# A change to a kernel

A Trainium2 kernel in Tile for eight cores. Each change is traced through the code before it is run; then its result is given, and at the end why.

## The inputs

From the reference program:

~~~python
D_MODEL = 1024
BATCH = 1
SEQ = 512
DEPTH = 1
CHUNK = 64
Q_BLOCK = 128
PLE_DIM = 256
EPS = 1e-6
NEG_INF = -1e30
MLA_HEADS = 8
MLA_Q_RANK = 256
MLA_KV_RANK = 128
MLA_NOPE = 64
MLA_ROPE = 32
MLA_QK = MLA_NOPE + MLA_ROPE
MLA_V = 64
ROPE_THETA = 10000.0
DIFF_HEADS = 4
DIFF_QK = 64
DIFF_V = 2 * DIFF_QK
MIX_WIDTH = MLA_HEADS * MLA_V + DIFF_HEADS * DIFF_V
NUM_BUCKETS = 32
MAX_DISTANCE = 1024
D_FF = 2816
CONV_WIDTH = 3
OFF_Q_LAT = 0
OFF_KV_LAT = OFF_Q_LAT + MLA_Q_RANK
OFF_K_ROPE = OFF_KV_LAT + MLA_KV_RANK
OFF_DIFF_Q = OFF_K_ROPE + MLA_ROPE
OFF_DIFF_K = OFF_DIFF_Q + DIFF_HEADS * 2 * DIFF_QK
OFF_DIFF_V = OFF_DIFF_K + DIFF_HEADS * 2 * DIFF_QK
IN_COLS = OFF_DIFF_V + DIFF_HEADS * DIFF_V
kernel_name = 'hybrid_mla_diffattn_convffn_ple'
~~~

The reference program's inputs, by name, type and shape, before any split over the cores:

~~~text
x: bfloat16 [1, 512, 1024]
p: bfloat16 [1, 1, 512, 256]
attn_norm_g: bfloat16 [1, 1024]
w_in: bfloat16 [1, 1024, 1952]
q_lat_norm_g: bfloat16 [1, 256]
w_uq: bfloat16 [1, 256, 768]
kv_lat_norm_g: bfloat16 [1, 128]
w_ukv: bfloat16 [1, 128, 1024]
mla_q_norm_g: bfloat16 [1, 96]
mla_k_norm_g: bfloat16 [1, 96]
diff_q_norm_g: bfloat16 [1, 64]
diff_k_norm_g: bfloat16 [1, 64]
lambda_q1: bfloat16 [1, 64]
lambda_k1: bfloat16 [1, 64]
lambda_q2: bfloat16 [1, 64]
lambda_k2: bfloat16 [1, 64]
diff_out_norm_g: bfloat16 [1, 128]
rel_bias: bfloat16 [32, 4]
w_out: bfloat16 [1, 1024, 1024]
ffn_norm_g: bfloat16 [1, 1024]
w_gate: bfloat16 [1, 1024, 2816]
w_up: bfloat16 [1, 1024, 2816]
conv_w: bfloat16 [1, 3, 2816]
conv_b: bfloat16 [1, 2816]
w_down: bfloat16 [1, 2816, 1024]
ple_norm_g: bfloat16 [1, 1024]
w_ple_gate: bfloat16 [1, 1024, 1024]
w_ple_proj: bfloat16 [1, 256, 1024]
~~~

## The kernel

This version passes the check below.

~~~python
import math
import numpy as np
import concourse.bass as bass
from concourse import mybir
from concourse.libnrt import PhysicalAddress
from concourse.replica_groups import get_dma_mask_from_physical, logical_to_physical_core_id
G8 = [list(range(8))]
BF = mybir.dt.bfloat16
F32 = mybir.dt.float32
F16 = mybir.dt.float16
A = mybir.ActivationFunctionType
O = mybir.AluOpType
X = mybir.AxisListType.X
AX = ("core_a", "core_b", "hbm")
PAIR = ("core_a", "core_b")
EPS = 1e-6
SY = mybir.DependencyInfo(mybir.DependencyClass.Sync, mybir.DependencyReason.DATA)
NS = mybir.DependencyInfo(mybir.DependencyClass.NoSync, mybir.DependencyReason.DATA)
NEG = -1e30
LAM_INIT = 0.2
BW = 736
XS = 1.0 / 16
def input_shard_spec():
    return {
        "p": (None, None, AX, None),
        "w_uq": (None, None, PAIR),
        "w_ukv": (None, None, PAIR),
        "rel_bias": (None, PAIR),
        "w_gate": (None, None, AX),
        "w_up": (None, None, AX),
        "conv_w": (None, None, AX),
        "conv_b": (None, AX),
        "w_down": (None, AX, None),
    }
def _bucket(rel):
    nb, me = 16, 8
    n = np.abs(rel)
    nf = np.maximum(n, 1).astype(np.float32)
    large = me + (np.log(nf / np.float32(me)) / np.float32(math.log(1024 / me)) * np.float32(nb - me)).astype(np.int32)
    large = np.minimum(large, nb - 1)
    return (rel > 0).astype(np.int32) * nb + np.where(n < me, n, large)
def _consts():
    ident = np.eye(128, dtype=np.float32)
    anti = ident[::-1].copy()
    i = np.arange(128)
    pair = (i[:, None] % 64 == i[None, :] % 64).astype(np.float32)
    blk = (i[:, None] // 64 == i[None, :] // 64).astype(np.float32)
    mask = np.zeros((128, 256), np.float32)
    for pp in range(128):
        mask[pp, (4 - pp // 32) * 64:] = NEG
    inv = np.float32(10000.0) ** (-np.arange(16, dtype=np.float32) / np.float32(16))
    def cs(pos):
        ang = pos.astype(np.float32)[..., None] * inv
        c, s = np.cos(ang), np.sin(ang)
        return np.concatenate([c, c, -s, s], axis=-1).astype(np.float32)
    kt = cs(np.arange(512).reshape(4, 128).T).reshape(128, 256)
    qt = []
    for par in range(2):
        qpos = np.stack([256 * u + 64 * (i // 32) + 32 * par + i % 32 for u in range(2)], axis=1)
        qt.append(cs(qpos).reshape(128, 128))
    oh = np.zeros((2, 32, BW), np.float32)
    for par in range(2):
        rel = np.arange(BW) - 479 - 32 * par
        ok = np.abs(rel) <= 511
        oh[par, _bucket(np.clip(rel, -511, 511)), np.arange(BW)] = ok
    bf = np.concatenate([anti, blk, mask], axis=1)
    return ident, bf, pair, kt, np.stack(qt), oh
def kernel(tc, ins, outs):
    import contextlib
    import ml_dtypes
    nc = tc.nc
    v, s, g, pe, sp = nc.vector, nc.scalar, nc.gpsimd, nc.tensor, nc.sync
    c_id, c_bf, c_pair, c_kt, c_qt, c_oh = _consts()
    bf16 = ml_dtypes.bfloat16
    c_id = nc.inline_tensor(c_id.astype(bf16), name="c_id")
    c_bf = nc.inline_tensor(c_bf.astype(bf16), name="c_bf")
    c_pair = nc.inline_tensor(c_pair, name="c_pair")
    c_kt = nc.inline_tensor(c_kt, name="c_kt")
    c_qt = nc.inline_tensor(c_qt, name="c_qt")
    c_oh = nc.inline_tensor(c_oh.astype(bf16), name="c_oh")
    s.preload_act_table_set("natural_log_exp_and_others")
    with contextlib.ExitStack() as st:
        W = st.enter_context(tc.sbuf_pool(name="w", bufs=1))
        R2 = st.enter_context(tc.sbuf_pool(name="rot", bufs=3))
        PS = st.enter_context(tc.psum_pool(name="ps", bufs=1))
        def nosync(a, b):
            tc.add_manual_dep(a.ins, b.ins.name, NS, reason="order")
        def T(name, shape, dt=BF, tag=None):
            return W.tile(shape, dt, name=name, tag=tag or name)
        def bank(name, slot, dt=F32):
            return PS.tile([128, 512 if dt == F32 else 1024], dt, name=name, tag="bank%d" % slot)
        def warm(n, slot, after=None, N=512):
            w = bank("warm", slot)
            with tc.high_priority(offset=-3000):
                for _ in range(n):
                    m_ = pe.matmul(w[:, 0:N], lhsT=wz[:, 0:128], rhs=wz[:, 0:N], start=True, stop=True)
                    if after is not None:
                        nosync(m_, after)
        x2d = ins["x"][0]
        w_in = ins["w_in"][0].rearrange("(k p) c -> p k c", p=128)
        identt = T("ident", [128, 128])
        sp.dma_start(out=identt[:], in_=c_id[:])
        ident = identt[:]
        x_sb = [T("x_sb%d" % t, [128, 1024], tag="A%d" % t) for t in range(4)]
        for t in range(2):
            sp.dma_start(out=x_sb[t][:], in_=x2d[128 * t:128 * t + 128, :])
        vp1 = T("vp1", [8, 128])
        s.dma_start(out=vp1[:], in_=ins["attn_norm_g"][0].rearrange("(k p) -> k p", p=128))
        pid = sp.partition_id()
        par = sp.snap(pid & 1)
        hj = sp.snap((pid >> 1) & 3)
        for t in range(2, 4):
            sp.dma_start(out=x_sb[t][:], in_=x2d[128 * t:128 * t + 128, :])
        def rows(name, n):
            return ins[name][0].rearrange("(k p) -> k p", p=128) if n > 1 else ins[name][0].unsqueeze(0)
        vp2 = T("vp2", [6, 128])
        g.dma_start(out=vp2[0:2, :], in_=rows("q_lat_norm_g", 2))
        g.dma_start(out=vp2[2:3, :], in_=rows("kv_lat_norm_g", 1))
        rb = T("rb", [32, 1])
        g.dma_start(out=rb[:], in_=ins["rel_bias"][:, :])
        g.dma_start(out=vp2[3:4, :], in_=rows("diff_out_norm_g", 1))
        g.dma_start(out=vp2[4:5, :].rearrange("p (h d) -> p h d", h=2), in_=ins["diff_q_norm_g"][0:1, :].unsqueeze(1).to_broadcast([1, 2, 64]))
        g.dma_start(out=vp2[5:6, :].rearrange("p (h d) -> p h d", h=2), in_=ins["diff_k_norm_g"][0:1, :].unsqueeze(1).to_broadcast([1, 2, 64]))
        ohs = T("ohs", [32, BW])
        sp.dma_start(out=ohs[:], in_=c_oh[bass.ds(par, 1)].rearrange("a b c -> (a b) c"))
        w_lat = [T("w_lat%d" % h, [128, 4, 416]) for h in range(2)]
        wv = T("wv", [128, 8, 128])
        wk = T("wk", [128, 8, 128])
        wq = T("wq", [128, 8, 128])
        for h in range(2):
            sp.dma_start(out=w_lat[h][:], in_=w_in[:, 4 * h:4 * h + 4, 0:416])
        w_ukv = T("w_ukv", [128, 256])
        w_uq = T("w_uq", [128, 2, 192])
        sp.dma_start(out=w_ukv[:], in_=ins["w_ukv"][0])
        sp.dma_start(out=w_uq[:], in_=ins["w_uq"][0].rearrange("(k p) c -> p k c", p=128))
        ktab = T("ktab", [128, 256], F32)
        sp.dma_start(out=ktab[:], in_=c_kt[:])
        qtab = T("qtab", [128, 128], F32)
        sp.dma_start(out=qtab[:], in_=c_qt[bass.ds(par, 1)].rearrange("a p c -> (a p) c"))
        sp.dma_start(out=wk[:], in_=w_in[:, :, bass.ds(hj * 128 + 928, 128)])
        gq = T("gq", [128, 96])
        gk = T("gk", [128, 96])
        g.dma_start(out=gk[:], in_=ins["mla_k_norm_g"][0].partition_broadcast(128))
        g.dma_start(out=gq[:], in_=ins["mla_q_norm_g"][0].partition_broadcast(128))
        wz = T("wz", [128, 512])
        v.memset(wz[:], 0.0)
        epsb = T("epsb", [128, 1], F32)
        v.memset(epsb[:], EPS)
        epsx = T("epsx", [128, 1], F32)
        v.memset(epsx[:], EPS * XS * XS)
        scb = T("scb", [128, 2], F32)
        v.memset(scb[:, 0:1], -0.5 * math.log(96.0))
        v.memset(scb[:, 1:2], -0.5 * math.log(64.0))
        ones = T("ones", [128, 2])
        v.memset(ones[:, 0:1], 1.0)
        v.memset(ones[:, 1:2], 0.5)
        onef = T("onef", [1, 1], F32)
        v.memset(onef[:], 1.0)
        fin = [T("fin%d" % c, [128, 4, 512]) for c in range(2)]
        for f_ in fin:
            v.memset(f_[:], 0.0)
        qdz = [T("qdz%d" % m, [128, 256]) for m in range(2)]
        for q_ in qdz:
            g.memset(q_[:], 0.0)
        gpar = g.partition_id()
        parg = g.snap(gpar & 1)
        mhalf = T("mhalf", [128, 1], F32)
        g.memset(mhalf[:], -0.5)
        gqr = T("gqr", [1, 96], F32)
        g.memset(gqr[:], 1.0)
        ssx = T("ssx", [128, 4], F32)
        ax = T("ax", [128, 4], F32)
        xT = [T("xT%d" % u, [128, 8, 256], F16) for u in range(2)]
        xq = [T("xq%d" % u, [128, 8, 128], F16) for u in range(2)]
        ET = mybir.EngineType
        region = tc.manual_schedule(engines={ET.PE, ET.DVE, ET.Activation, ET.Pool})
        region.__enter__()
        junk = [T("junk%d" % e, [128, 1024]) for e in range(2)]
        xd, xa = [None] * 4, [None] * 4
        ND = 5
        def sumsq(t):
            s.activation(junk[0][:], x_sb[t][:], A.Square, accum_out=ssx[:, t:t + 1])
        def sumsq_d(t):
            v.scalar_tensor_tensor(junk[1][:], x_sb[t][:], 1.0, x_sb[t][:], O.mult, O.mult, accum_out=ssx[:, t:t + 1])
        def tr(t):
            xd[t] = bank("xd", t, BF)
            xa[t] = bank("xa", 4 + t % 2, BF)
            for k in range(8):
                o, c = (xd[t], k) if k < ND else (xa[t], k - ND)
                pe.transpose(o[:, 128 * c:128 * c + 128], x_sb[t][:, 128 * k:128 * k + 128], ident)
        def dummy(n, N=512):
            for _ in range(n):
                pe.matmul(wbank[:, 0:N], lhsT=wz[:, 0:128], rhs=wz[:, 0:N], start=True, stop=True)
        def evac_d(t):
            v.tensor_tensor(xT[t // 2][:, 0:ND, 128 * (t % 2):128 * (t % 2) + 128], xd[t][:, 0:128 * ND].rearrange("p (k r) -> p k r", r=128), vc1[:, 0:ND].unsqueeze(2).to_broadcast([128, ND, 128]), O.mult)
        def evac_a(t):
            for k in range(ND, 8):
                s.activation(xT[t // 2][:, k, 128 * (t % 2):128 * (t % 2) + 128], xa[t][:, 128 * (k - ND):128 * (k - ND) + 128], A.Copy, scale=vc1[:, k:k + 1])
        def halves(a, n):
            return a.rearrange("p k (c i) -> p k c i", i=n)
        def pick(u):
            for t in range(2):
                g.tensor_copy(
                    halves(xq[u][:, :, 64 * t:64 * t + 64], 32),
                    halves(xT[u][:, :, 128 * t:128 * t + 128], 64)[:, :, :, bass.ds(parg * 32, 32)],
                )
        selb = T("selb", [128, 64])
        g.tensor_copy(selb[:].rearrange("p (c i) -> p c i", i=32), ident.rearrange("p (c i) -> p c i", i=64)[:, :, bass.ds(parg * 32, 32)])
        self_ = T("self", [128, 64], F32)
        g.tensor_copy(self_[:], selb[:])
        identf = T("identf", [128, 128], F32)
        g.tensor_copy(identf[:], ident)
        wbank = bank("warm", 7)
        dummy(5)
        vp1p = bank("vc1p", 6, BF)
        pe.transpose(vp1p[:, 0:8], vp1[:], ident[0:8, 0:8])
        vc1 = T("vc1", [128, 8], F32)
        v.tensor_scalar(vc1[:], vp1p[:, 0:8], XS, None, O.mult)
        id16t = T("id16", [128, 128], F16)
        id16 = id16t[:]
        dummy(1)
        tr(0)
        sumsq(0)
        evac_d(0)
        dummy(1)
        tr(1)
        evac_a(0)
        evac_d(1)
        dummy(1)
        tr(2)
        evac_a(1)
        evac_d(2)
        pick(0)
        dummy(1, 256)
        tr(3)
        evac_a(2)
        evac_d(3)
        evac_a(3)
        pick(1)
        brow = T("brow", [1, BW])
        for h in range(2):
            bps = bank("bps", (0, 7)[h])
            pe.matmul(bps[0:1, 0:BW // 2], lhsT=rb[:], rhs=ohs[:, h * BW // 2:(h + 1) * BW // 2], start=True, stop=True)
            s.activation(brow[:, h * BW // 2:(h + 1) * BW // 2], bps[0:1, 0:BW // 2], A.Copy)
        v.tensor_copy(id16t[:], ident)
        sumsq_d(2)
        sumsq(1)
        sumsq_d(3)
        lnx = T("lnx", [128, 4], F32)
        se128 = T("se128", [128, 4], F32)
        g.tensor_scalar(se128[:], ssx[:], 128 * EPS * XS * XS / 1024, 128 * EPS * EPS * XS * XS, O.mult, O.add)
        se64 = T("se64", [128, 4])
        g.tensor_scalar(se64[:], ssx[:], 64 * EPS * XS * XS / 1024, 64 * EPS * EPS * XS * XS, O.mult, O.add)
        bd = nc.dram_tensor("bias_scratch", [1, BW], BF)
        sp.dma_start(out=bd[:, :], in_=brow[:])
        sp.dma_start(out=wq[:], in_=w_in[:, :, bass.ds(hj * 128 + 416, 128)])
        sp.dma_start(out=wv[:], in_=w_in[:, :, bass.ds(hj * 128 + 1440, 128)])
        cb = T("cb", [128, 512])
        sp.dma_start(out=cb[:], in_=c_bf[:])
        anti, blk, maskr = cb[:, 0:128], cb[:, 128:256], cb[:, 256:512]
        bias = T("bias", [128, 768])
        for u in range(2):
            K = 256 + 256 * u
            for c in range(4):
                sp.dma_start(out=bias[32 * c:32 * c + 32, 256 * u:256 * u + K], in_=bass.AP(bd, 256 * (1 - u) + 64 * c, [[1, 32], [1, K]]))
        vp3 = T("vp3", [16, 128])
        sp.dma_start(out=vp3[0:8, :], in_=rows("ffn_norm_g", 8))
        sp.dma_start(out=vp3[8:16, :], in_=rows("ple_norm_g", 8))
        cw = T("cw", [4, 352])
        sp.dma_start(out=cw[0:3, :], in_=ins["conv_w"][0])
        sp.dma_start(out=cw[3:4, :], in_=ins["conv_b"][0:1, :])
        lv = T("lv", [128, 4, 64])
        for i, nm_ in enumerate(("lambda_q1", "lambda_k1", "lambda_q2", "lambda_k2")):
            sp.dma_start(out=lv[:, i, :], in_=ins[nm_][0].partition_broadcast(128))
        w_g = T("w_g", [128, 8, 352])
        w_u = T("w_u", [128, 8, 352])
        for wt, nm_ in ((w_g, "w_gate"), (w_u, "w_up")):
            for h in range(2):
                sp.dma_start(out=wt[:, 4 * h:4 * h + 4, :], in_=ins[nm_][0].rearrange("(k p) c -> p k c", p=128)[:, 4 * h:4 * h + 4, :])
        p_sb = T("p_sb", [64, 256])
        sp.dma_start(out=p_sb[:], in_=ins["p"][0, 0])
        w_out = [T("w_out%d" % h, [128, 4, 1024]) for h in range(2)]
        wo = ins["w_out"][0].rearrange("(k p) c -> p k c", p=128)
        for kt in range(8):
            sp.dma_start(out=w_out[kt // 4][:, kt % 4, :], in_=wo[:, kt, :])
        xr = T("xr", [128, 512])
        for n in range(2):
            sp.dma_start(out=xr[64 * n:64 * n + 64, :], in_=x2d[bass.ds(pid * 64, 64), 512 * n:512 * n + 512])
        pairM = T("pairM", [128, 128], F32)
        sp.dma_start(out=pairM[:], in_=c_pair[:])
        kAB = T("kAB", [128, 4, 2, 32], F32)
        qAB = T("qAB", [128, 2, 2, 32], F32)
        def rope_table(tab, src, gg, n):
            sv = src[:].rearrange("p (t a h i) -> p t a h i", a=2, h=2, i=16)
            g.tensor_tensor(tab[:, :, 0, :], src[:].rearrange("p (t a i) -> p t a i", a=2, i=32)[:, :, 0, :], gg[:, 64:96].unsqueeze(1).to_broadcast([128, n, 32]), O.mult)
            for h in range(2):
                g.tensor_tensor(tab[:, :, 1, 16 * h:16 * h + 16], sv[:, :, 1, h, :], gg[:, 80 - 16 * h:96 - 16 * h].unsqueeze(1).to_broadcast([128, n, 16]), O.mult)
        g.tensor_tensor(gqr[:, 0:64], gq[0:1, 0:64], gk[0:1, 0:64], O.mult)
        rope_table(kAB, ktab, gk, 4)
        zk = [bank("zk%d" % u, 1 + u) for u in range(2)]
        for h in range(2):
            if h == 1:
                vc2p = bank("vc2p", 6, BF)
                pe.transpose(vc2p[:, 0:6], vp2[:], ident[0:6, 0:6])
            for u in range(2):
                for k in range(4):
                    pe.matmul(zk[u][:, 0:256], lhsT=w_lat[h][:, k, 256:384], rhs=xT[u][:, 4 * h + k, :], start=(h == 0 and k == 0), stop=(h == 1 and k == 3))
        vc2 = T("vc2", [128, 6], F32)
        v.tensor_copy(vc2[:], vc2p[:, 0:6])
        rps = bank("rps", 3)
        for t in range(4):
            for k in range(8):
                pe.matmul(rps[:, 32 * t:32 * t + 32], lhsT=xT[t // 2][:, k, 128 * (t % 2):128 * (t % 2) + 128], rhs=w_lat[k // 4][:, k % 4, 384:416], start=(k == 0), stop=(k == 7))
        zq = bank("zq", 5)
        def zq_mm(u):
            for i in range(2):
                for k in range(8):
                    pe.matmul(zq[:, 256 * i + 128 * u:256 * i + 128 * u + 128], lhsT=w_lat[k // 4][:, k % 4, 128 * i:128 * i + 128], rhs=xq[u][:, k, :], start=(k == 0), stop=(k == 7))
        gdqk = T("gdqk", [128, 1], F32)
        g.tensor_tensor(gdqk[:], vc2[:, 4:5], vc2[:, 5:6], O.mult)
        god = T("god", [128, 1], F32)
        g.tensor_scalar(god[:], vc2[:, 3:4], 1.0 - LAM_INIT, 1.0, O.mult, O.mult)
        zkT = T("zkT", [128, 512], F16)
        sqk = T("sqk", [128, 512])
        for u in range(2):
            v.tensor_scalar(zkT[:, 256 * u:256 * u + 256], zk[u][:, 0:256], vc2[:, 2:3], None, O.mult)
            s.activation(sqk[:, 256 - 256 * u:512 - 256 * u], zk[1 - u][:, 0:256], A.Square)
        s.activation(lnx[:], ssx[:], A.Ln, bias=epsx[:], scale=XS * XS / 1024)
        s.activation(ax[:], lnx[:], A.Exp, scale=-0.5)
        zq_mm(0)
        mps = [bank("mps0", 4), bank("mps1", 6)]
        mkv = [d[:].rearrange("p (t m c) -> p t m c", m=2, c=128) for d in mps]
        for t in range(4):
            pe.matmul(mps[t // 2][:, 256 * (t % 2):256 * (t % 2) + 256], lhsT=zkT[:, 128 * t:128 * t + 128], rhs=w_ukv[:], start=True, stop=True)
        ssp = bank("ssp", 0)
        pe.matmul(ssp[:, 0:4], lhsT=identf[:], rhs=se128[:], start=True, stop=False)
        for t in range(4):
            pe.matmul(ssp[:, t:t + 1], lhsT=sqk[:, 128 * t:128 * t + 128], rhs=ones[:, 0:1], start=False, stop=(t == 3))
        gqp = bank("gqp", 7)
        pe.matmul(gqp[0:96, 0:1], lhsT=gqr[:], rhs=onef[:], start=True, stop=True)
        msq = T("msq", [128, 8, 64], F32)
        for h in range(2):
            s.activation(msq[:, 4 * h:4 * h + 4, :], mkv[h][:, :, :, 0:64].rearrange("p t m c -> p (t m) c"), A.Square)
        krs = T("krs", [128, 4, 32], F32)
        v.tensor_tensor(krs[:], rps[:, 0:128].rearrange("p (t c) -> p t c", c=32), ax[:].unsqueeze(2).to_broadcast([128, 4, 32]), O.mult)
        krq = T("krq", [128, 4, 32], F32)
        krA = T("krA", [128, 4, 32], F32)
        krB = T("krB", [128, 4, 32], F32)
        g.tensor_tensor(krA[:], krs[:], kAB[:, :, 0, :], O.mult)
        for h in range(2):
            g.tensor_tensor(krB[:, :, 16 * h:16 * h + 16], krs[:, :, 16 - 16 * h:32 - 16 * h], kAB[:, :, 1, 16 * h:16 * h + 16], O.mult)
        g.tensor_tensor(krA[:], krA[:], krB[:], O.add)
        rope_table(qAB, qtab, gq, 2)
        lnl = T("lnl", [128, 6], F32)
        sl_ = T("sl", [128, 6], F32)
        sl2 = T("sl2", [128, 6], F32)
        s.activation(lnl[:, 0:4], ssp[:, 0:4], A.Ln, scale=1.0 / 128)
        s.activation(sl2[:, 0:4], lnl[:, 0:4], A.Exp, scale=-1.0)
        s.activation(sl_[:, 0:4], lnl[:, 0:4], A.Exp, scale=-0.5)
        zq_mm(1)
        mss = T("mss", [128, 12], F32)
        mssv = mss[:].rearrange("p (t m) -> p t m", m=2)
        mln = T("mln", [128, 12], F32)
        mrs = T("mrs", [128, 12], F32)
        mrv = mrs[:].rearrange("p (t m) -> p t m", m=2)
        mrl = T("mrl", [128, 6, 2], F32)
        mrlf = mrl[:].rearrange("p t m -> p (t m)")
        krss = T("krss", [128, 4], F32)
        gqk = T("gqk", [96, 1], F32)
        v.tensor_tensor(krq[:], krs[:], krs[:], O.mult)
        v.tensor_reduce(krss[:], krq[:], X, O.add)
        v.tensor_copy(gqk[:], gqp[0:96, 0:1])
        v.tensor_reduce(mss[:, 0:8], msq[:], X, O.add)
        v.tensor_tensor(mssv[:, 0:4], mssv[:, 0:4], sl2[:, 0:4].unsqueeze(2).to_broadcast([128, 4, 2]), O.mult)
        v.tensor_tensor(mssv[:, 0:4], mssv[:, 0:4], krss[:].unsqueeze(2).to_broadcast([128, 4, 2]), O.add)
        s.activation(mln[:, 0:8], mss[:, 0:8], A.Ln, bias=epsb[:], scale=1.0 / 96)
        s.activation(mrs[:, 0:8], mln[:, 0:8], A.Exp, scale=-0.5)
        zqT = T("zqT", [128, 512], F16)
        for i in range(2):
            v.tensor_scalar(zqT[:, 256 * i:256 * i + 256], zq[:, 256 * i:256 * i + 256], vc2[:, i:i + 1], None, O.mult)
        sqq = T("sqq", [128, 512])
        s.activation(sqq[:], zq[:], A.Square)
        kd = bank("kd", 1)
        for u in range(2):
            for k in range(8):
                pe.matmul(kd[:, 256 * u:256 * u + 256], lhsT=wk[:, k, :], rhs=xT[u][:, k, :], start=(k == 0), stop=(k == 7))
            if u == 0:
                mq = bank("mq", 7)
                for u_ in range(2):
                    for i in range(2):
                        pe.matmul(mq[:, 192 * u_:192 * u_ + 192], lhsT=zqT[:, 256 * i + 128 * u_:256 * i + 128 * u_ + 128], rhs=w_uq[:, i, :], start=(i == 0), stop=(i == 1))
        qraw = mq[:, 0:384].rearrange("p (t d) -> p t d", d=96)
        qmn = T("qmn", [128, 4, 96], F16)
        qrr = T("qrr", [128, 2, 2, 32], F32)
        qA = T("qA", [128, 2, 2, 32], F32)
        qB = T("qB", [128, 2, 2, 32], F32)
        mqsq = T("mqsq", [128, 384], F32)
        kmn = T("kmn", [128, 4, 2, 96], F16)
        vm = T("vm", [128, 4, 2, 64])
        v.tensor_tensor(mrl[:, 0:4], mrv[:, 0:4], sl_[:, 0:4].unsqueeze(2).to_broadcast([128, 4, 2]), O.mult)
        g.tensor_tensor(kmn[:, :, :, 64:96], krA[:].unsqueeze(2).to_broadcast([128, 4, 2, 32]), mrv[:, 0:4].unsqueeze(3).to_broadcast([128, 4, 2, 32]), O.mult)
        for h in range(2):
            v.tensor_tensor(kmn[:, 2 * h:2 * h + 2, :, 0:64], mkv[h][:, :, :, 0:64], mrl[:, 2 * h:2 * h + 2, :].unsqueeze(3).to_broadcast([128, 2, 2, 64]), O.mult)
        v.tensor_copy(qrr[:].rearrange("p u m d -> p (u m) d"), qraw[:, :, 64:96])
        s.activation(qmn[:, :, 0:64], qraw[:, :, 0:64], A.Copy)
        s.activation(mqsq[:], mq[:, 0:384], A.Square)
        g.tensor_tensor(qA[:], qrr[:], qAB[:, :, 0, :].unsqueeze(2).to_broadcast([128, 2, 2, 32]), O.mult)
        for h in range(2):
            g.tensor_tensor(qB[:, :, :, 16 * h:16 * h + 16], qrr[:, :, :, 16 - 16 * h:32 - 16 * h], qAB[:, :, 1, 16 * h:16 * h + 16].unsqueeze(2).to_broadcast([128, 2, 2, 16]), O.mult)
        g.tensor_tensor(qmn[:, :, 64:96], qA[:].rearrange("p u m d -> p (u m) d"), qB[:].rearrange("p u m d -> p (u m) d"), O.add)
        ssq = bank("ssq", 3)
        for t in range(2):
            pe.matmul(ssq[64 * t:64 * t + 64, 0:2], lhsT=self_[:], rhs=se128[:].rearrange("p (u t) -> p t u", t=2)[:, t], start=True, stop=False)
        for u in range(2):
            for i in range(2):
                pe.matmul(ssq[:, u:u + 1], lhsT=sqq[:, 256 * i + 128 * u:256 * i + 128 * u + 128], rhs=ones[:, 1:2], start=False, stop=(u == 1 and i == 1))
        dsk = T("dsk", [128, 512])
        s.activation(dsk[:], kd[:], A.Square)
        s.activation(lnl[:, 4:6], ssq[:, 0:2], A.Ln, scale=1.0 / 128)
        s.activation(sl2[:, 4:6], lnl[:, 4:6], A.Exp, scale=-1.0)
        s.activation(sl_[:, 4:6], lnl[:, 4:6], A.Exp, scale=-0.5)
        v.tensor_reduce(mss[:, 8:12], mqsq[:].rearrange("p (t d) -> p t d", d=96), X, O.add)
        v.tensor_tensor(mssv[:, 4:6], mssv[:, 4:6], sl2[:, 4:6].unsqueeze(2).to_broadcast([128, 2, 2]), O.mult)
        rdk = T("rdk", [128, 512], F32)
        kdT = T("kdT", [128, 512])
        rdq = T("rdq", [128, 256], F32)
        vd = T("vd", [128, 4, 128])
        s.activation(mln[:, 8:12], mss[:, 8:12], A.Ln, bias=epsb[:], scale=1.0 / 96)
        s.activation(mrs[:, 8:12], mln[:, 8:12], A.Exp, scale=-0.5, bias=scb[:, 0:1])
        g.tensor_tensor(mrl[:, 4:6], mrv[:, 4:6], sl_[:, 4:6].unsqueeze(2).to_broadcast([128, 2, 2]), O.mult)
        lp = T("lp", [128, 2, 64], F32)
        lvv = lv[:].rearrange("p (a b) d -> p a b d", b=2)
        qd = bank("qd", 2)
        def qd_mm(u):
            for k in range(8):
                pe.matmul(qd[:, 128 * u:128 * u + 128], lhsT=wq[:, k, :], rhs=xq[u][:, k, :], start=(k == 0), stop=(k == 7))
        kmT = T("kmT", [96, 2, 512], F16)
        ktp = bank("ktp", 0, F16)
        for t in range(4):
            for m in range(2):
                pe.transpose(ktp[0:96, 512 * m + 128 * t:512 * m + 128 * t + 128], kmn[:, t, m, :], id16)
        v.tensor_copy(kmT[:], ktp[0:96, :].rearrange("p (m c) -> p m c", m=2))
        dkp = bank("dkp", 3)
        pe.matmul(dkp[:], lhsT=blk, rhs=dsk[:], start=True, stop=False)
        for t in range(4):
            pe.matmul(dkp[:, 128 * t:128 * t + 128], lhsT=se64[:, t:t + 1].to_broadcast([128, 128]), rhs=ident, start=False, stop=(t == 3))
        qd_mm(0)
        qtp = bank("qtp", 5, F16)
        for i in range(4):
            pe.transpose(qtp[0:96, 128 * i:128 * i + 128], qmn[:, i, :], id16)
        qmT = T("qmT", [96, 4, 128], F16)
        v.tensor_scalar(qmT[:].rearrange("p m c -> p (m c)"), qtp[0:96, 0:512], gqk[:], None, O.mult)
        qd_mm(1)
        s.activation(rdk[:], dkp[:], A.Ln, scale=1.0 / 64)
        s.activation(rdk[:], rdk[:], A.Exp, scale=-0.5)
        dsq = T("dsq", [128, 256])
        s.activation(dsq[:], qd[:, 0:256], A.Square)
        for h in range(2):
            v.tensor_tensor(vm[:, 2 * h:2 * h + 2], mkv[h][:, :, :, 64:128], sl_[:, 2 * h:2 * h + 2].unsqueeze(2).unsqueeze(3).to_broadcast([128, 2, 2, 64]), O.mult)
        for u in range(2):
            lo = 512 * u
            g.tensor_tensor(bias[:, lo:lo + 256], bias[:, lo:lo + 256], maskr, O.add)
        vc3p = bank("vc3p", 4, BF)
        vc3 = T("vc3", [128, 16], F32)
        cwc = T("cwc", [128, 12], F32)
        def late_vecs():
            pe.transpose(vc3p[:, 0:16], vp3[:], ident[0:16, 0:16])
            for m in range(3):
                M = 96 if m == 2 else 128
                pe.transpose(vc3p[0:M, 16 + 4 * m:20 + 4 * m], cw[:, 128 * m:128 * m + M], ident[0:4, 0:4])
            s.activation(vc3[:], vc3p[:, 0:16], A.Copy)
            s.activation(cwc[:, 0:8], vc3p[:, 16:24], A.Copy)
            s.activation(cwc[0:96, 8:12], vc3p[0:96, 24:28], A.Copy)
        sm = T("sm", [128, 8], F32)
        nm = T("nm", [128, 8], F32)
        rc = T("rc", [128, 8], F32)
        steps = [(1, 1, (0,)), (0, 1, (0,)), (0, 1, (1,)), (0, 0, (0,)), (0, 0, (1,)), (1, 1, (1,)), (1, 0, (0, 1))]
        SB, PB, TP, TB = [None] * 7, [None] * 7, [None] * 7, [None] * 7
        def col(f, u, m):
            return 4 * f + 2 * u + m
        def stS(i):
            f, u, ms = steps[i]
            K = 256 + 256 * u
            sps = SB[i] = bank("sps", (5, 0, 3, 7, 5, 0, 3)[i])
            for e, m in enumerate(ms):
                o = sps[:, K * e:K * e + K]
                if f == 0:
                    pe.matmul(o, lhsT=qdz[m][:, 128 * u:128 * u + 128], rhs=kdT[:, 0:K], start=True, stop=False)
                    pe.matmul(o, lhsT=anti, rhs=bias[:, 256 * u:256 * u + K], start=False, stop=True)
                else:
                    pe.matmul(o, lhsT=qmT[:, 2 * u + m, :], rhs=kmT[:, m, 0:K], start=True, stop=False)
                    pe.matmul(o[:, K - 256:K], lhsT=anti, rhs=maskr, start=False, stop=True)
        def stM(i, split=False):
            f, u, ms = steps[i]
            K = 256 + 256 * u
            c = col(f, u, ms[0])
            n = len(ms)
            v.tensor_reduce(nm[:, c:c + n], SB[i][:, 0:K * n].rearrange("p (e k) -> p e k", e=n), X, O.max, negate=True)
            q = 8 + 2 * u + ms[0]
            def unit():
                v.tensor_tensor(nm[:, c:c + n], nm[:, c:c + n], mrlf[:, q:q + n], O.mult)
            if split:
                return unit
            if f == 1:
                unit()
        def stE(i):
            f, u, ms = steps[i]
            K = 256 + 256 * u
            P = PB[i] = R2.tile([128, 512], F16, name="P", tag="P", bufs=7)
            for e, m in enumerate(ms):
                c = col(f, u, m)
                s.activation(P[:, K * e:K * e + K], SB[i][:, K * e:K * e + K], A.Exp, bias=nm[:, c:c + 1], scale=(mrlf[:, 8 + 2 * u + m:9 + 2 * u + m] if f == 1 else 1.0), accum_out=sm[:, c:c + 1])
        def width(i):
            f, u, ms = steps[i]
            return (256 + 256 * u) * len(ms)
        nt = [0]
        def fill(n=1):
            for _ in range(n):
                pe.matmul(oM[:, 256:512], lhsT=wz[:, 0:128], rhs=wz[:, 0:256], start=True, stop=True)
        def stT(i):
            TP[i] = bank("tp", (1, 2, 1, 7, 5)[nt[0]], BF if steps[i][0] == 0 else F16)
            nt[0] += 1
            for b in range(width(i) // 128):
                pe.transpose(TP[i][:, 128 * b:128 * b + 128], PB[i][:, 128 * b:128 * b + 128], ident if steps[i][0] == 0 else id16)
        def stC(i, eng=0):
            TB[i] = R2.tile([128, 512], BF if steps[i][0] == 0 else F16, name="PT", tag="PT", bufs=4)
            w = width(i)
            if eng == 0:
                v.tensor_copy(TB[i][:, 0:w], TP[i][:, 0:w])
            else:
                s.activation(TB[i][:, 0:w], TP[i][:, 0:w], A.Copy)
        rcn = T("rcn", [128, 2], F32)
        odn = T("odn", [128, 2, 128])
        ods = T("ods", [128, 128], F32)
        oss = T("oss", [128, 2], F32)
        esm = T("esm", [128, 2], F32)
        def rcp(u):
            v.reciprocal(rc[:, 2 * u:2 * u + 2], sm[:, 2 * u:2 * u + 2])
        def rcm(u):
            v.scalar_tensor_tensor(rcn[:, u:u + 1], rc[:, 2 * u + 1:2 * u + 2], nlam[:], sm[:, 2 * u:2 * u + 1], O.mult, O.mult)
            v.scalar_tensor_tensor(esm[:, u:u + 1], sm[:, 2 * u:2 * u + 1], EPS, sm[:, 2 * u:2 * u + 1], O.mult, O.mult)
        def rms(u):
            s.activation(ods[:], oD[:, 128 * u:128 * u + 128], A.Square, accum_out=oss[:, u:u + 1])
            s.activation(oss[:, u:u + 1], oss[:, u:u + 1], A.Ln, bias=esm[:, u:u + 1], scale=1.0 / 128)
            s.activation(oss[:, u:u + 1], oss[:, u:u + 1], A.Exp, scale=-0.5)
        def stX(i):
            u = steps[i][1]
            w = width(i)
            Pc = R2.tile([128, 512], BF, name="Pc", tag="Pc", bufs=2)
            v.scalar_tensor_tensor(Pc[:, 0:w], PB[i][:, 0:w], rcn[:, u:u + 1], PB[i - 1][:, 0:w], O.mult, O.add)
            PB[i] = Pc
        def stO(i):
            f, u, ms = steps[i]
            nb = 2 + 2 * u
            if f == 0:
                for b in range(nb):
                    pe.matmul(oD[:, 128 * u:128 * u + 128], lhsT=TB[i][:, 128 * b:128 * b + 128], rhs=vd[:, b, :], start=(b == 0), stop=(b == nb - 1))
                return
            for e, m in enumerate(ms):
                for b in range(nb):
                    lh = TB[i][:, 128 * (nb * e + b):128 * (nb * e + b) + 128]
                    pe.matmul(oM[:, 128 * u + 64 * m:128 * u + 64 * m + 64], lhsT=lh, rhs=vm[:, b, m, :], start=(b == 0), stop=(b == nb - 1))
        vps = bank("vps", 6)
        def v_mm(t):
            for k in range(8):
                pe.matmul(vps[:, 128 * t:128 * t + 128], lhsT=xT[t // 2][:, k, 128 * (t % 2):128 * (t % 2) + 128], rhs=wv[:, k, :], start=(k == 0), stop=(k == 7))
        stS(0)
        dqp = bank("dqp", 7)
        pe.matmul(dqp[:, 0:256], lhsT=blk, rhs=dsq[:], start=True, stop=False)
        for u in range(2):
            for t in range(2):
                c = 128 * u + 64 * t
                pe.matmul(dqp[:, c:c + 64], lhsT=se64[:, 2 * u + t:2 * u + t + 1].to_broadcast([128, 128]), rhs=selb[:], start=False, stop=(u == 1 and t == 1))
        g.tensor_tensor(lp[:], lvv[:, :, 0, :], lvv[:, :, 1, :], O.mult)
        s.activation(rdq[:], dqp[:, 0:256], A.Ln, scale=1.0 / 64)
        s.activation(rdq[:], rdq[:], A.Exp, scale=-0.5, bias=scb[:, 1:2])
        v_mm(0)
        late_vecs()
        for wt in (w_g, w_u):
            for k in range(8):
                g.tensor_scalar(wt[:, k, :], wt[:, k, :], vc3[:, k:k + 1], 1.0, O.mult, O.mult)
        oM = bank("oM", 4)
        v_mm(1)
        v_mm(2)
        v.tensor_tensor(kdT[:], kd[:], rdk[:], O.mult)
        stM(0)
        stE(0)
        for m in range(2):
            h = slice(64 * m, 64 * m + 64)
            v.scalar_tensor_tensor(qdz[m][h, :], qd[h, 0:256], gdqk[h], rdq[h], O.mult, O.mult)
        ls = T("ls", [128, 2], F32)
        nlam = T("nlam", [128, 1], F32)
        v.tensor_reduce(ls[:], lp[:], X, O.add)
        s.activation(ls[:], ls[:], A.Exp)
        stS(1)
        stS(2)
        def vd_c(t):
            s.activation(vd[:, t, :], vps[:, 128 * t:128 * t + 128], A.Copy, scale=ax[:, t:t + 1])
        for t in range(3):
            vd_c(t)
        stM(1)
        stE(1)
        stT(0)
        v_mm(3)
        stM(2)
        stE(2)
        vd_c(3)
        stC(0)
        stS(3)
        stM(3)
        stE(3)
        stS(4)
        stO(0)
        v.tensor_tensor(nlam[:], ls[:, 1:2], ls[:, 0:1], O.subtract)
        v.tensor_scalar(nlam[:], nlam[:], -LAM_INIT, None, O.add)
        stM(4)
        stE(4)
        stS(5)
        M5 = stM(5, True)
        rcp(1)
        M5()
        stE(5)
        stS(6)
        rcm(1)
        M6 = stM(6, True)
        rcp(0)
        M6()
        stE(6)
        rcm(0)
        oD = bank("oD", 6)
        stX(2)
        fill(8)
        stT(5)
        stC(5)
        stT(2)
        stC(2, 1)
        stX(4)
        stT(6)
        stC(6)
        stT(4)
        stO(5)
        stO(2)
        stC(4)
        yds = T("yds", [128, 256])
        yms = T("yms", [128, 256])
        omn = T("omn", [128, 256])
        otp = bank("otp", 3, BF)
        omp = bank("omp", 7, BF)
        v.reciprocal(rc[:, 4:8], sm[:, 4:8])
        rms(1)
        stO(6)
        v.tensor_tensor(omn[:].rearrange("p (c d) -> p c d", d=64), oM[:, 0:256].rearrange("p (c d) -> p c d", d=64), rc[:, 4:8].unsqueeze(2).to_broadcast([128, 4, 64]), O.mult)
        stO(4)
        rms(0)
        for u in range(2):
            pe.transpose(omp[:, 128 * u:128 * u + 128], omn[:, 128 * u:128 * u + 128], ident)
        wbank = bank("warm", 1)
        dummy(3)
        v.tensor_copy(yms[:], omp[:, 0:256])
        for u in (1, 0):
            v.tensor_scalar(odn[:, u, :], oD[:, 128 * u:128 * u + 128], oss[:, u:u + 1], None, O.mult)
            pe.transpose(otp[:, 128 * u:128 * u + 128], odn[:, u, :], ident)
        pps = bank("pps", 0, BF)
        for k in range(2):
            pe.transpose(pps[:, 64 * k:64 * k + 64], p_sb[:, 128 * k:128 * k + 128], ident[0:64, 0:64])
        v.tensor_scalar(yds[:], otp[:, 0:256], god[:], None, O.mult)
        dummy(1)
        pT = T("pT", [128, 2, 64])
        s.activation(pT[:].rearrange("p k r -> p (k r)"), pps[:, 0:128], A.Copy, scale=0.5)
        region.__exit__(None, None, None)
        y2 = T("y2", [128, 2, 8, 32])
        yd, ym = y2[:, 0], y2[:, 1]
        with tc.collective(replica_groups=G8, shared_outs=[y2[:]], sems=2) as cc:
            inc = [cc.remote_dma_broadcast_einops(dst, src[:].rearrange("p (q i) -> p q i", i=32), remote_sem=cc.sems[c], rearrange="R p S f -> S p R f") for c, (dst, src) in enumerate(((ym, yms), (yd, yds)))]
            for c in range(2):
                cc.wait_inc(cc.sems[c], inc[c], acquire=[(ym, yd)[c]])
        region = tc.manual_schedule(engines={ET.PE, ET.DVE, ET.Activation})
        region.__enter__()
        FP = ((0, 1), (1, 2), (2, 4))
        x1p = [bank("x1p%d" % c, (2, 7, 6)[c]) for c in range(3)]
        def x1_mm(part, c, js):
            lo, hi = FP[c]
            for j in js:
                for n in range(2):
                    pe.matmul(x1p[c][64 * n:64 * n + 64, 0:128 * (hi - lo)], lhsT=(ym, yd)[part].rearrange("p r c -> p (r c)")[:, 64 * j:64 * j + 64], rhs=w_out[part][:, j, 512 * n + 128 * lo:512 * n + 128 * hi], start=(part == 0 and j == 0), stop=(part == 1 and j == 3))
        for c in range(3):
            x1_mm(0, c, range(4))
        x1b = [T("x1b%d" % c, [128, 128 * (hi - lo)]) for c, (lo, hi) in enumerate(FP)]
        h1T = [T("h1T%d" % c, [128, hi - lo, 128]) for c, (lo, hi) in enumerate(FP)]
        h1p = [bank("h1p%d" % c, (4, 5, 3)[c], BF) for c in range(3)]
        ss1 = T("ss1", [128, 3], F32)
        sqj = T("sqj", [128, 512], BF)
        def x1_b(c):
            lo, hi = FP[c]
            v.tensor_tensor(x1b[c][:], x1p[c][:, 0:128 * (hi - lo)], xr[:, 128 * lo:128 * hi], O.add)
        def x1_t(c):
            lo, hi = FP[c]
            for k in range(hi - lo):
                pe.transpose(h1p[c][:, 128 * k:128 * k + 128], x1b[c][:, 128 * k:128 * k + 128], ident)
            if c < 2:
                s.activation(h1T[c][:].rearrange("p k r -> p (k r)"), h1p[c][:, 0:128 * (hi - lo)], A.Copy)
            else:
                v.tensor_copy(h1T[c][:].rearrange("p k r -> p (k r)"), h1p[c][:, 0:128 * (hi - lo)])
        x1_mm(1, 0, range(4))
        x1_b(0)
        x1_mm(1, 1, range(4))
        x1_b(1)
        x1_mm(1, 2, range(2))
        x1_t(0)
        x1_mm(1, 2, range(2, 4))
        x1_b(2)
        x1_t(1)
        x1_t(2)
        for c, (lo, hi) in enumerate(FP):
            s.activation(sqj[:, 128 * lo:128 * hi], x1b[c][:], A.Square, accum_out=ss1[:, c:c + 1])
        ss1t = T("ss1t", [128, 1], F32)
        v.tensor_reduce(ss1t[:], ss1[:], X, O.add)
        pss = bank("pss", 0)
        pe.matmul(pss[:, 0:64], lhsT=ss1t[:].to_broadcast([128, 128]), rhs=pairM[:, 0:64], start=True, stop=True)
        wbank = bank("warm", 1)
        dummy(2)
        x1 = T("x1", [128, 512], F32)
        for c, (lo, hi) in enumerate(FP):
            v.tensor_tensor(x1[:, 128 * lo:128 * hi], x1p[c][:, 0:128 * (hi - lo)], xr[:, 128 * lo:128 * hi], O.add)
        r1s = T("r1s", [128, 64], F32)
        s.activation(r1s[:], pss[:, 0:64], A.Ln, bias=epsb[:], scale=1.0 / 1024)
        s.activation(r1s[:], r1s[:], A.Exp, scale=-0.5)
        s.preload_act_table_set("silu_and_others")
        hT = [T("hT%d" % c, [128, 8, hi - lo, 2, 64]) for c, (lo, hi) in enumerate(FP)]
        r1b = T("r1b", [128, 8, 64], F32)
        with tc.collective(replica_groups=G8, shared_outs=[h[:] for h in hT] + [r1b[:]], sems=4) as cc:
            inc = [
                cc.remote_dma_broadcast_einops(hT[c][:].rearrange("p r k n i -> p r (k n i)"), h1T[c][:].rearrange("p k r -> p (k r)"), remote_sem=cc.sems[c], repeat="R p f -> S p R f")
                for c in range(3)
            ]
            inc.append(cc.remote_dma_broadcast_einops(r1b[:], r1s[:], remote_sem=cc.sems[3], repeat="R p f -> S p R f"))
            for c in range(4):
                cc.wait_inc(cc.sems[c], inc[c], acquire=[(hT + [r1b])[c][:]])
        r1bc = r1b[:].rearrange("p r i -> p (r i)")
        Ms = [128, 128, 96]
        kb = [(c, k, n) for c, (lo, hi) in enumerate(FP) for k in range(lo, hi) for n in range(2)]
        def ffn_mm(ps, w, m, c, k, n):
            return pe.matmul(ps[0:Ms[m], :], lhsT=w[:, 4 * n + k, 128 * m:128 * m + Ms[m]], rhs=hT[c][:, :, k - FP[c][0], n, :], start=(c, k, n) == kb[0], stop=(c, k, n) == kb[-1])
        gps = [bank("gps%d" % m, (6, 7, 0)[m]) for m in range(3)]
        g0 = None
        for c in range(3):
            for m in range(3):
                for e in kb:
                    if e[0] == c:
                        gm = ffn_mm(gps[m], w_g, m, *e)
                        g0 = g0 or gm
        w_pg = T("w_pg", [128, 8, 1024])
        w_d = T("w_d", [128, 3, 1024])
        for m in range(3):
            d_ = sp.dma_start(out=w_d[0:Ms[m], m, :], in_=ins["w_down"][0, 128 * m:128 * m + Ms[m]])
            tc.add_manual_dep(d_.ins, g0.ins.name, SY, reason="after the broadcast")
        w_pp = T("w_pp", [128, 2, 1024])
        d_ = sp.dma_start(out=w_pp[:], in_=ins["w_ple_proj"][0].rearrange("(k p) c -> p k c", p=128))
        tc.add_manual_dep(d_.ins, g0.ins.name, SY, reason="after the broadcast")
        for h in range(4):
            d_ = sp.dma_start(out=w_pg[:, 2 * h:2 * h + 2, :], in_=ins["w_ple_gate"][0].rearrange("(k p) c -> p k c", p=128)[:, 2 * h:2 * h + 2, :])
            tc.add_manual_dep(d_.ins, g0.ins.name, SY, reason="after the broadcast")
        ups = [bank("ups%d" % m, 1 + m) for m in range(3)]
        for m in range(3):
            for e in kb:
                ffn_mm(ups[m], w_u, m, *e)
        act = [T("act%d" % m, [128, 512]) for m in range(3)]
        gn = [T("gn%d" % m, [128, 512], F32, tag="A%d" % m) for m in range(3)]
        cv = [R2.tile([128, 512], F32, name="cv", tag="cv", bufs=3) for m in range(3)]
        def f_gn(m):
            v.tensor_tensor(gn[m][0:Ms[m], :], gps[m][0:Ms[m], :], r1bc[0:Ms[m], :], O.mult)
        def f_id(m):
            s.activation(cv[m][0:Ms[m], :], gn[m][0:Ms[m], :], A.Identity, scale=cwc[0:Ms[m], 4 * m + 2:4 * m + 3], bias=cwc[0:Ms[m], 4 * m + 3:4 * m + 4])
        def f_tap(m):
            for j in (1, 2):
                v.scalar_tensor_tensor(cv[m][0:Ms[m], j:512], gn[m][0:Ms[m], 0:512 - j], cwc[0:Ms[m], 4 * m + 2 - j:4 * m + 3 - j], cv[m][0:Ms[m], j:512], O.mult, O.add)
        def f_silu(m):
            s.activation(cv[m][0:Ms[m], :], cv[m][0:Ms[m], :], A.Silu)
        def f_r1(e, m):
            e.tensor_tensor(cv[m][0:Ms[m], :], cv[m][0:Ms[m], :], r1bc[0:Ms[m], :], O.mult)
        def f_act(m):
            v.tensor_tensor(act[m][0:Ms[m], :], cv[m][0:Ms[m], :], ups[m][0:Ms[m], :], O.mult)
        f_gn(0)
        f_id(0)
        f_gn(1)
        f_id(1)
        f_tap(0)
        f_silu(0)
        f_gn(2)
        f_id(2)
        f_tap(1)
        f_silu(1)
        f_r1(g, 0)
        f_tap(2)
        f_silu(2)
        f_r1(g, 1)
        f_act(0)
        f_act(1)
        f_r1(v, 2)
        f_act(2)
        NP = 4
        ds = [T("ds%d" % c, [128, 8, 128]) for c in range(NP)]
        dr = [T("dr%d" % c, [128, 8, 128]) for c in range(NP)]
        dps = []
        def down_mm(dp, c, S0, ms):
            for m in ms:
                for e in range(4):
                    for n in range(2):
                        pe.matmul(dp[64 * n:64 * n + 64, 128 * e:128 * e + 128], lhsT=act[m][0:Ms[m], 64 * (S0 + e):64 * (S0 + e) + 64], rhs=w_d[0:Ms[m], m, 512 * n + 128 * c:512 * n + 128 * c + 128], start=(m == 0 and e == 0), stop=(m == 2 and e == 3))
        def down(c, part=(0, 4)):
            tiles = []
            for S0 in part:
                dp = bank("dp", (4, 5, 6)[len(dps) % 3])
                dps.append(dp)
                tiles.append((dp, S0))
            if c == 0:
                for dp, S0 in tiles:
                    down_mm(dp, c, S0, (0, 1))
            for dp, S0 in tiles:
                down_mm(dp, c, S0, (2,) if c == 0 else (0, 1, 2))
                o = ds[c][:, S0:S0 + 4, :].rearrange("p s f -> p (s f)")
                if c == 0 and S0 == 0:
                    v.tensor_copy(o, dp[:])
                else:
                    s.activation(o, dp[:], A.Copy)
        xs = [T("xs%d" % c, [128, 128], F32) for c in range(NP)]
        x2 = T("x2", [128, 512], F32, tag="rdk")
        x2b = [T("x2b%d" % c, [128, 128]) for c in range(NP)]
        h2T = T("h2T", [128, 4, 2, 64])
        ss2 = T("ss2", [128, NP], F32)
        ssm = T("ssm", [128, 2], F32)
        def ple_sum(c):
            cs = slice(128 * c, 128 * c + 128)
            if c < 1:
                v.tensor_reduce(xs[c][:], dr[c][:].rearrange("p r f -> p f r"), X, O.add)
                a = xs[c][:]
            else:
                x2p = bank("x2p", (1, 4, 5)[c % 3])
                for r in range(8):
                    pe.matmul(x2p[:, 0:128], lhsT=ident, rhs=dr[c][:, r, :], start=(r == 0), stop=(r == 7))
                a = x2p[:, 0:128]
            v.tensor_tensor(x2b[c][:], a, x1[:, cs], O.add)
            s.activation(sqj[:, cs], x2b[c][:], A.Square, scale=1.0 / 16, accum_out=(ss2[:, c:c + 1] if c < NP - 1 else ssm[:, 1:2]))
            return a
        h2ps = [None] * NP
        def ple_t(c):
            h2ps[c] = bank("h2p", (2, 6, 2, 6)[c], BF)
            pe.transpose(h2ps[c][:, 0:128], x2b[c][:], ident)
            for n in range(2):
                v.tensor_scalar(h2T[:, c, n, :], h2ps[c][:, 64 * n:64 * n + 64], vc3[:, 8 + 4 * n + c:9 + 4 * n + c], None, O.mult)
        def ple_g(c, ns=(0, 1)):
            for n_ in ns:
                for n in range(2):
                    pe.matmul(gp[64 * n:64 * n + 64, :], lhsT=h2T[:, c, n_, :], rhs=w_pg[:, 4 * n_ + c, 512 * n:512 * n + 512], start=(c == 0 and n_ == 0), stop=(c == NP - 1 and n_ == 1))
        def ple_x2(c, a):
            cs = slice(128 * c, 128 * c + 128)
            (v if c >= 1 else g).tensor_tensor(x2[:, cs], a, x1[:, cs], O.add)
        down(0)
        down(1)
        down(2)
        down(3, (0,))
        xa_ = [None] * NP
        gp = bank("gp", 0)
        ps2 = bank("ps2", 7)
        r2 = T("r2", [128, 1], F32)
        down(3, (4,))
        with tc.collective(replica_groups=G8, shared_outs=[d[:] for d in dr], sems=NP) as cc:
            inc = [cc.remote_dma_broadcast_einops(dr[c][:], ds[c][:], remote_sem=cc.sems[c], rearrange="R p S f -> S p R f") for c in range(NP)]
            for c in range(NP):
                cc.wait_inc(cc.sems[c], inc[c], acquire=[dr[c][:]])
        xa_[0] = ple_sum(0)
        ple_t(0)
        ple_x2(0, xa_[0])
        xa_[1] = ple_sum(1)
        ple_g(0)
        ple_t(1)
        g.tensor_tensor(ssm[:, 0:1], ss2[:, 0:1], ss2[:, 1:2], O.add)
        xa_[2] = ple_sum(2)
        ple_g(1)
        ple_t(2)
        g.tensor_tensor(ssm[:, 0:1], ssm[:, 0:1], ss2[:, 2:3], O.add)
        xa_[3] = ple_sum(3)
        ppj = bank("ppj", 3)
        for k in range(2):
            for n in range(2):
                pe.matmul(ppj[64 * n:64 * n + 64, :], lhsT=pT[:, k, :], rhs=w_pp[:, k, 512 * n:512 * n + 512], start=(k == 0), stop=(k == 1))
        ple_t(3)
        ple_g(2, (0,))
        pe.matmul(ps2[:, 0:2], lhsT=pairM[:], rhs=ssm[:], start=True, stop=True)
        v.tensor_scalar(r2[:], ps2[:, 0:1], ps2[:, 1:2], 4.0 * EPS, O.add, O.add)
        g.tensor_tensor(r2[:], r2[:], mhalf[:], O.pow)
        ple_g(2, (1,))
        ple_g(3)
        for c in range(1, NP):
            ple_x2(c, xa_[c])
        gt = T("gt", [128, 512], F32, tag="kmT")
        ob = T("ob", [128, 512])
        for c in range(2):
            cs = slice(256 * c, 256 * c + 256)
            s.activation(gt[:, cs], gp[:, cs], A.Tanh, scale=r2[:])
        for c in range(2):
            cs = slice(256 * c, 256 * c + 256)
            v.scalar_tensor_tensor(gt[:, cs], gt[:, cs], 1.0, ppj[:, cs], O.add, O.mult)
        for c in range(2):
            cs = slice(256 * c, 256 * c + 256)
            v.tensor_tensor(ob[:, cs], gt[:, cs], x2[:, cs], O.add)
        region.__exit__(None, None, None)
        ov = outs[0][0].rearrange("(h r p) (n f) -> h n p r f", p=64, n=2, h=2)
        for n in range(2):
            (sp, s)[n].dma_start(out=ov[0, n, :, 0], in_=ob[64 * n:64 * n + 64, :])
        with tc.collective(replica_groups=G8, shared_outs=[fin[0][:], fin[1][:]], sems=2) as cc:
            for arm in tc.SwitchCoreId([ET.Pool], n=128):
                me = arm.logical % 8
                base = arm.logical - me
                root = logical_to_physical_core_id(base, arm.node_id_4)
                to = PhysicalAddress.from_phys(root, node_id=arm.node_id_4)
                masks = [get_dma_mask_from_physical(logical_to_physical_core_id(base + r, arm.node_id_4), root) for r in range(8)]
                if me > 0:
                    cc.remote_dma(fin[me // 4][:, me % 4], ob[:], remote_sem=cc.sems[me // 4], pid=to.pnc, routing_id=to.rid, dma_engine_mask=masks[me])
                else:
                    cc.wait_entry_barrier(synchronizes=[fin[0][:], fin[1][:]])
                    for h in range(2):
                        cc.wait_inc(cc.sems[h], sum(bin(m).count("1") for m in masks[max(1, 4 * h):4 * h + 4]), acquire=[fin[h][:]])
        for h in range(2):
            for n in range(2):
                (sp, s)[n].dma_start(out=ov[h, n, :, 1 - h:], in_=fin[h][64 * n:64 * n + 64, 1 - h:])
~~~

## The check

Each version is built for the chip and then run in the instruction-level simulator with its race detector on. The run must end, and the outputs must be finite and agree with the reference within bounds. A version can fail by a data race, a semaphore race, a deadlock, NaN or inf, wrong values, a read of memory that it has not written, or a refusal by the build. The simulator fills memory that was never written with NaN and refuses most reads of bytes that still belong to an earlier tile. Tile gives a tile its slot at its first write; tiles of one tag take their slots in the order in which the code first writes them, while other ready work may be reordered; a deadlock over slots is found when the kernel is built. The race detector takes semaphore waits and drains, with what follows from them, as order. Queue order serves between TensorE's matmuls and transposes, except in the row-tile case below; on another engine it does not order a compute instruction's write after an earlier compute instruction's read, whatever the distance. It also counts as data races, when nothing orders them, two engines on one PSUM bank and 32-partition quadrant, reads included; two matmuls from different row tiles of one tiling mode into one bank and quadrant; and two Pool instructions in which different Q7 cores both read or both write the same 16 partitions, the cores being counted from each operand's start partition. A wait on an engine's compute instruction covers its earlier compute instructions. Most reads of SBUF or PSUM bytes last written under another tensor's name are refused, padding included.

## Change 1, to the kernel above

~~~diff
--- before.py
+++ after.py
@@ -156,9 +156,7 @@
         v.memset(ones[:, 1:2], 0.5)
         onef = T("onef", [1, 1], F32)
         v.memset(onef[:], 1.0)
-        fin = [T("fin%d" % c, [128, 4, 512]) for c in range(2)]
-        for f_ in fin:
-            v.memset(f_[:], 0.0)
+        fin = nc.dram_tensor("fin", [512, 1024], BF)
         qdz = [T("qdz%d" % m, [128, 256]) for m in range(2)]
         for q_ in qdz:
             g.memset(q_[:], 0.0)
@@ -908,7 +906,7 @@
         ov = outs[0][0].rearrange("(h r p) (n f) -> h n p r f", p=64, n=2, h=2)
         for n in range(2):
             (sp, s)[n].dma_start(out=ov[0, n, :, 0], in_=ob[64 * n:64 * n + 64, :])
-        with tc.collective(replica_groups=G8, shared_outs=[fin[0][:], fin[1][:]], sems=2) as cc:
+        with tc.collective(replica_groups=G8, shared_outs=[fin[:, :]], sems=2) as cc:
             for arm in tc.SwitchCoreId([ET.Pool], n=128):
                 me = arm.logical % 8
                 base = arm.logical - me
@@ -916,11 +914,13 @@
                 to = PhysicalAddress.from_phys(root, node_id=arm.node_id_4)
                 masks = [get_dma_mask_from_physical(logical_to_physical_core_id(base + r, arm.node_id_4), root) for r in range(8)]
                 if me > 0:
-                    cc.remote_dma(fin[me // 4][:, me % 4], ob[:], remote_sem=cc.sems[me // 4], pid=to.pnc, routing_id=to.rid, dma_engine_mask=masks[me])
+                    cc.remote_dma(fin[64 * me:64 * me + 64, :].rearrange("p (n f) -> n p f", n=2), ob[:], remote_sem=cc.sems[me // 4], pid=to.pnc, routing_id=to.rid, dma_engine_mask=masks[me])
                 else:
-                    cc.wait_entry_barrier(synchronizes=[fin[0][:], fin[1][:]])
+                    cc.wait_entry_barrier(synchronizes=[fin[:, :]])
                     for h in range(2):
-                        cc.wait_inc(cc.sems[h], sum(bin(m).count("1") for m in masks[max(1, 4 * h):4 * h + 4]), acquire=[fin[h][:]])
-        for h in range(2):
-            for n in range(2):
-                (sp, s)[n].dma_start(out=ov[h, n, :, 1 - h:], in_=fin[h][64 * n:64 * n + 64, 1 - h:])
+                        cc.wait_inc(cc.sems[h], sum(bin(m).count("1") for m in masks[max(1, 4 * h):4 * h + 4]), acquire=[fin[256 * h:256 * h + 256, :]])
+        o2 = outs[0][0]
+        sp.dma_start(out=o2[64:160, :], in_=fin[64:160, :])
+        s.dma_start(out=o2[160:256, :], in_=fin[160:256, :])
+        sp.dma_start(out=o2[256:384, :], in_=fin[256:384, :])
+        s.dma_start(out=o2[384:512, :], in_=fin[384:512, :])
~~~

### Trace

1. The diff, hunk by hunk.
 - Hunk 1 removes the SBUF tiles `fin0`, `fin1` ([128, 4, 512] BF each, W pool, own tags) and their two `v.memset` calls. It adds `fin = nc.dram_tensor("fin", [512, 1024], BF)`.
 - Hunk 2 changes `shared_outs` from the two tiles to `fin[:, :]`; `sems=2` stays.
 - Hunk 3 changes the destination of `cc.remote_dma` to a row block of `fin` seen as `n p f`, and changes `synchronizes` and both `acquire` lists.
 - Hunk 3 also replaces four SBUF-to-output DMAs by four DRAM-to-output DMAs on `sp` and `s`.

2. Space and removed instructions. Two tiles of 4 * 512 * 2 = 4096 bytes per partition go away, so SBUF use falls by 8192 bytes. The memsets run on VectorE before the first `manual_schedule` region opens, so no position in that region moves. They gave the old tiles a slot and filled block 0 of `fin[0]`, which no peer writes. A DRAM tensor made by `nc.dram_tensor` needs no slot, as `bd` shows by being written by one DMA and read by others. No wait in the printed code was written by hand on a memset. Closed.

3. Who writes each row of `fin`? The sender branch is `if me > 0`.
 - Trip me = 1 writes rows 64 to 127.
 - Trip me = 4 writes rows 256 to 319.
 - Trip me = 7 writes rows 448 to 511.
 - Rows 0 to 63 have no writer.
 The reads are `fin[64:160]`, `fin[160:256]`, `fin[256:384]` and `fin[384:512]`, which together cover rows 64 to 511 once. Does anything read rows 0 to 63? The `acquire` for h = 0 names `fin[0:256, :]`, which declares ownership; no data instruction takes rows 0 to 63. The unwritten rows reach no output.

4. Does the data land in the right place? `ob` holds, at partition 64n + p and column f, the value for local row p and model column 512n + f, as `ov[0, n, :, 0]` paired with `ob[64 * n:64 * n + 64, :]` shows. In `fin[64*me:64*me+64, :].rearrange("p (n f) -> n p f", n=2)` the element (n, p, f) is row 64*me + p, column 512n + f. If the elements pair in row-major order, source element (64n + p, f) meets destination (n, p, f), which is correct. The copies to `o2` keep row and column. Rows 0 to 63 of the output come from the root's `ob`, as before. No two output DMAs overlap.

5. Semaphores. Peers 1 to 3 raise `cc.sems[0]` and peers 4 to 7 raise `cc.sems[1]`, chosen by `me // 4`. The root waits for the popcounts of `masks[1:4]` on semaphore 0 and of `masks[4:8]` on semaphore 1, as before. Is the count still what the DMA posts? The wait counts bits of `dma_engine_mask`. The Trainium skill's DMA page says the spread over engines depends on the slowest non-unit dimension of each side: that was 128 and 128, and is now 2 on the destination and 128 on the source. The same page says a software-generated DMA posts from all of its engines whatever the shape. How a masked remote DMA divides a dimension of 2 is not printed, so no mismatch is shown.

6. Order of the final reads. `wait_inc(cc.sems[0], ..., acquire=[fin[0:256, :]])` covers rows 64 to 159 and 160 to 255. The h = 1 wait covers rows 256 to 511. Each read lies inside a single acquired range. `bd` is a plain DRAM tensor written on `sp` and read back into `bias` with no explicit semaphore, so ordering through DRAM tensors is tracked. The entry barrier names all of `fin`. The sender reads `ob` after both `v.tensor_tensor(ob[:, cs], ...)` writes, as before. No data race is found.

7. Are the operands of the remote DMA of one shape? The source is `ob[:]`, shape [128, 512]. The destination is now [2, 64, 512]. Both hold 65536 elements, but the dimension lists differ. Before, `fin[me // 4][:, me % 4]` was [128, 512] against [128, 512].
 Could the two be brought to a common form? The destination has strides 512, 1024 and 1 for n, p and f. Merging n and p into one dimension of 128 needs stride(n) = 64 * stride(p), that is 512 = 65536, which is false. So the destination cannot be flattened to [128, 512].
 The other way is to split the source partition axis into (2, 64). That gives an SBUF-side pattern whose second dimension steps whole partitions. The Trainium skill's DMA page warns that the partition is taken only from dim 0, so later steps stay inside one partition's row and the data mis-addresses. A builder that keeps each side's own pattern and pairs elements by order would avoid both forms. Which of these the builder does is not printed.

8. Do the neighbours bear on this? Other plain DMAs that split columns by n are written as two DMAs: `xr[64 * n:64 * n + 64, :]` is loaded once per n, and `ov[0, n, :, 0]` is stored once per n. Shapes are otherwise made equal by hand, as with `c_oh[...].rearrange("a b c -> (a b) c")` for `ohs`. This is consistent with a need for equal shapes but does not prove one. The question stays open, leaning to a refusal.

9. Is a plain DRAM tensor a legal remote destination? Earlier collectives name only SBUF tiles as `shared_outs`, and SBUF offsets agree across cores running one program. `fin` is declared with name, shape and dtype only, with no kind or sharing attribute. The sender must form the address of the root's copy from `pid=to.pnc` and `routing_id=to.rid`. The skill's DMA page says entry 0 of the DGE table is the SBUF base and DRAM entries start at 1, so a DRAM address is looked up separately from the SBUF base. The debugging page treats a remote DMA into HBM as something that can exist, so the hardware does not forbid it. Whether this builder resolves a peer's private DRAM tensor is not printed. This is a second point where the build could refuse.

10. The four new output DMAs. `fin[64:160, :]` is [96, 1024] BF against `o2[64:160, :]`, the same shape. The dtype matches the output that `ob` was already stored to without a cast. HBM to HBM on `sp` and `s` is a plain copy, and 128 or 96 rows of 2 KiB are far under the descriptor limit. Closed.

11. Weighing. Row mapping, semaphore choice, acquire ranges, final copies and space all close. Two doubts remain, both on `cc.remote_dma`: [2, 64, 512] against [128, 512] operands that cannot be flattened to match, and a private DRAM tensor as target on another core. Either would be met while the kernel is built, before any value is computed. If the builder accepts both, the values should be right. The forecast is a refusal by the build, held with moderate confidence.

Verdict before the run: the build refuses it (chance of passing: 40 in 100).

### Result

The version produced NaN or inf.

~~~text
concourse.bass_interp.WorkerFailure: Worker process crashed during simulation: 3 (exit code 1), 5 (exit code 1), 6 (exit code 1), 7 (exit code 1), 8 (exit code 1)
Worker 3 raised bass_rust.NonfiniteError: fin has 98304 nan elements, 100%
(The other workers' errors are in this exception's `raised`, and on stderr.)
~~~

## Trying a fix

The message says that on worker 3 a read of `fin` met 98304 NaN elements, 100% of the read. 98304 is 96 * 1024, so it is `fin[64:160, :]` or `fin[160:256, :]`; the later copies read 128 * 1024 = 131072. Every core runs these output DMAs, but each `cc.remote_dma` writes the root's `fin` only, under `if me > 0`. On the seven other cores nothing writes `fin`, and worker 3 is likely one of them. The removed `v.memset(f_[:], 0.0)` lines had given every core finite data; steps 2 and 3 of the trace looked only at the root's copy. A repair can write `fin` on every core before the collective. Zeros from `wz`, right after the declaration, do so with the same order before `shared_outs` that the memsets had, and keep the DRAM destination.

~~~diff
--- before.py
+++ after.py
@@ -158,4 +158,7 @@
         v.memset(onef[:], 1.0)
         fin = nc.dram_tensor("fin", [512, 1024], BF)
+        for a in range(4):
+            for n in range(2):
+                sp.dma_start(out=fin[128 * a:128 * a + 128, 512 * n:512 * n + 512], in_=wz[:])
         qdz = [T("qdz%d" % m, [128, 256]) for m in range(2)]
         for q_ in qdz:
~~~

The eight DMAs cover 4 * 128 rows by 2 * 512 columns, so all of `fin` is finite on every core, and the root's rows 64 to 511 are then overwritten by the peers after the entry barrier. `wz` is zeroed earlier and never rewritten, and no SBUF is added. The risks are a fault on the root that the crash hid, such as the count or pairing of the [2, 64, 512] destination, and the order of the fills before remote writes. Chance of passing: 77 in 100.

The patched version passed the check.

The run confirms that zeros from `wz` on every core close the unwritten read, and that the [2, 64, 512] pairing and the wait counts on the root pass; it was not run on a chip. The patch cures the fault and keeps the DRAM destination. It costs eight extra DMAs of [128, 512] per core; half of what the two for rows 0 to 127 write, rows 0 to 63, is read by no copy.

## Why change 1 failed

The rule comes from the check and its message: the simulator fills memory that was never written with NaN, and the run stops at a read of `fin` that meets NaN elements. It is applied on each core to that core's own `fin`, and a remote write to `to` fills only the root's.

In the passing kernel `v.memset(f_[:], 0.0)` filled both tiles on every core, so the peers copied out zeros.

On a chip the peers would copy leftover bytes into output rows that the passing kernel fills with zeros, the root's rows would be unaffected, and only the checker objects (not run).

The trace in hindsight. Step 3 went wrong. It said the reads "cover rows 64 to 511 once" and checked the writers "Trip me = 1" to "Trip me = 7" against them, as if those writes landed in every core's buffer. They land only on the root, as `pid=to.pnc` shows, while the four final copies have no `if`. Following one core with `me` = 3 through its own `fin` would have found no writer.

Step 2 closed too soon: it said that the memsets "filled block 0 of `fin[0]`, which no peer writes", which is true, but on seven cores they were the only writer of every block.

Steps 7 to 9 and 11 leaned to a refusal. The build accepted the [2, 64, 512] destination and the plain DRAM target, and the patched version keeps both, so neither is a fault under the check. Step 3's "The unwritten rows reach no output", step 10's "Closed" for the four copies, step 11's count of the final copies among what closes, and its "If the builder accepts both, the values should be right" were false as well, since on seven cores those copies read only unwritten rows. Step 6's ordering holds for the root; on a peer no write of `fin` existed to be ordered.

To carry over. When a gather buffer loses its initial fill and its readers run on every core, trace who writes it on a core that only sends, not just on the root.
